# A change to a kernel

A Trainium2 kernel in Tile. Each change is traced through the code before it is run; then its result is given, and at the end why.

## The inputs

From the reference program:

~~~python
D_MODEL = 1024
BATCH = 1
SEQ = 4096
DEPTH = 1
DEC_BATCH = 8
DEC_SEQ = 8
PAST_LEN = 4096
PAGE_SIZE = 128
HEAD_DIM = 64
ATTN_HEADS = D_MODEL // 128
KV_HEADS = max(1, ATTN_HEADS // 4)
Q_PER_KV = ATTN_HEADS // KV_HEADS
ATTN_DIM = ATTN_HEADS * HEAD_DIM
KV_DIM = KV_HEADS * HEAD_DIM
WINDOW = 128
ATTN_BLOCK = WINDOW
MEM_HEADS = 4
MEM_DIM = MEM_HEADS * HEAD_DIM
N_MEM = 256
CONV_DIM = D_MODEL - ATTN_DIM - MEM_DIM
CONV_W = 3
CONV_BUF = CONV_W - 1
MIX_DIM = CONV_DIM + ATTN_DIM + MEM_DIM
IN_DIM = 4 * CONV_DIM + 2 * ATTN_DIM + 2 * KV_DIM + 2 * MEM_DIM
RMS_EPS = 1e-6
kernel_name = "hymba_conv_swa_sink_memxattn_step"
_drawn_inputs = setup_inputs
def setup_inputs(seed: int = 0) -> dict:
    key = jax.random.key(seed)
    ks = jax.random.split(key, 20)
    f32 = jnp.float32
    nrm = lambda k, shp, sc: jax.random.normal(k, shp, f32) * sc
    return {
        "x_prompt": nrm(ks[0], (BATCH, SEQ, D_MODEL), 1.0),
        "x_sample": nrm(ks[1], (DEC_BATCH, DEC_SEQ, D_MODEL), 1.0),
        "mem_prompt": nrm(ks[2], (BATCH, N_MEM, D_MODEL), 1.0),
        "cache_win_k": nrm(ks[3], (DEPTH, DEC_BATCH, WINDOW, KV_HEADS, HEAD_DIM), 1.0),
        "cache_win_v": nrm(ks[4], (DEPTH, DEC_BATCH, WINDOW, KV_HEADS, HEAD_DIM), 1.0),
        "state_conv": nrm(ks[5], (DEPTH, DEC_BATCH, CONV_BUF, CONV_DIM), 1.0),
        "cache_mem_k": nrm(ks[6], (DEPTH, DEC_BATCH, N_MEM, MEM_HEADS, HEAD_DIM), 1.0),
        "cache_mem_v": nrm(ks[7], (DEPTH, DEC_BATCH, N_MEM, MEM_HEADS, HEAD_DIM), 1.0),
        "norm_pre": 1.0 + nrm(ks[8], (DEPTH, D_MODEL), 0.05),
        "norm_post": 1.0 + nrm(ks[9], (DEPTH, D_MODEL), 0.05),
        "norm_mem": 1.0 + nrm(ks[10], (DEPTH, D_MODEL), 0.05),
        "w_in": nrm(ks[11], (DEPTH, D_MODEL, IN_DIM), D_MODEL ** -0.5),
        "conv_w": nrm(ks[12], (DEPTH, CONV_W, CONV_DIM), CONV_W ** -0.5),
        "attn_sinks": nrm(ks[13], (DEPTH, ATTN_HEADS), 0.5),
        "w_mem_kv": nrm(ks[14], (DEPTH, D_MODEL, 2 * MEM_DIM), D_MODEL ** -0.5),
        "w_out": nrm(ks[15], (DEPTH, MIX_DIM, D_MODEL), MIX_DIM ** -0.5),
    }
def setup_inputs(seed=0):
    import zlib
    import numpy as np
    out = dict(_drawn_inputs(seed))
    spreads = {}
    factors = {'attn_sinks': 8.0}
    for name, (base, spread) in spreads.items():
        noise = np.random.default_rng([zlib.crc32(name.encode()), seed]).standard_normal(out[name].shape)
        drawn = base * np.exp(spread * noise) if base else spread * noise
        out[name] = jnp.asarray(drawn.astype(out[name].dtype))
    for name, factor in factors.items():
        out[name] = (out[name] * factor).astype(out[name].dtype)
    return out
~~~

## The kernel

This version passes the check below. Parts that the changes do not touch are left out, as marked.

~~~python
from contextlib import ExitStack
import concourse.bass as bass
import concourse.tile as tile
from concourse import mybir
from concourse.masks import make_identity
from concourse._compat import with_exitstack
F32 = mybir.dt.float32
F32R = mybir.dt.float32r
U8 = mybir.dt.uint8
AF = mybir.ActivationFunctionType
ALU = mybir.AluOpType
AX = mybir.AxisListType
P = 128
D = 1024
KT = D // P
HD = 64
NS = 64
NB = 8
N0 = 256
NC = 384
NCH = 11
EPS = 1e-6
SCALE = 0.125
NEG = -3.0e38
def chunk_tokens(c):
    return N0 if c == 0 else NC
def chunk_start(c):
    return 0 if c == 0 else N0 + (c - 1) * NC
def f(ap):
    return ap.bitcast(F32)
@with_exitstack
def hybrid_layer(ctx: ExitStack, tc: tile.TileContext, a: dict):
    nc = tc.nc
    TE, V, S, G, DMA = nc.tensor, nc.vector, nc.scalar, nc.gpsimd, nc.sync
    const = ctx.enter_context(tc.tile_pool(name="const", bufs=1))
    wpool = ctx.enter_context(tc.tile_pool(name="wpool", bufs=12))
    rawpool = ctx.enter_context(tc.tile_pool(name="rawpool", bufs=2))
    tiny = ctx.enter_context(tc.tile_pool(name="tiny", bufs=4))
    ps = ctx.enter_context(tc.tile_pool(name="ps", bufs=1, space=bass.MemoryType.PSUM))
    proj = ctx.enter_context(ExitStack())
    hpool = proj.enter_context(tc.tile_pool(name="hpool", bufs=20, side="right"))
    xpool = proj.enter_context(tc.tile_pool(name="xpool", bufs=2, side="right"))
    def psum(tag, name):
        return ps.tile([P, 512], F32, tag=tag, name=name, bufs={"z": 3, "s": 2, "t": 2}.get(tag, 1))
    ident = const.tile([P, P], F32, name="ident")
    make_identity(nc, ident)
    ones = const.tile([P, 1], F32, name="ones")
    V.memset(ones, 1.0)
    mhalf = const.tile([P, 4], F32, name="mhalf")
    G.memset(mhalf, -0.5)
    gpre = const.tile([P, KT], F32, name="gpre")
    gmem = const.tile([P, KT], F32, name="gmem")
    convw = const.tile([P, 2, 3], F32, name="convw")
    sink = const.tile([P, 8], F32, name="sink")
    nsink = const.tile([P, 8], F32, name="nsink")
    wmask = const.tile([P, 2, P], U8, name="wmask")
    zs = const.tile([P, 14, NS], F32, name="zs")
    mix_s = const.tile([P, 8, NS], F32, name="mix_s")
    rowd = [tc.dram_tile([chunk_tokens(c) + (NS if c == 0 else 0)], F32, name=f"rowd{c}") for c in range(NCH)]
    mixd = [tc.dram_tile([P, 8, chunk_tokens(c)], F32, name=f"mixd{c}") for c in range(NCH)]
    def split(hi, lo, src, hi_engine=S):
        if hi_engine is S:
            S.copy(hi, src)
        else:
            hi_engine.tensor_copy(hi, src)
        V.tensor_tensor(lo, src, f(hi), op=ALU.subtract)
    def load_weight(src, name, rawpool=rawpool):
        w = wpool.tile([P, 2, 1024], F32R, tag="w", name=name)
        for i in range(2):
            cs = slice(512 * i, 512 * i + 512)
            raw = rawpool.tile([P, 512], F32, tag="raw", name=f"{name}r{i}")
            DMA.dma_start(raw, src[:, cs])
            split(w[:, 0, cs], w[:, 1, cs], raw)
        return w
    def prep_load(c, ph):
        ns = NS if c == 0 else 0
        n = ns + chunk_tokens(c)
        xh = []
        for half in range(2):
            t = xpool.tile([P, 4, NC], F32, tag="x", name=f"x{ph}_{c}_{half}")
            src = a["xt0"] if c == 0 else a["xt"][c - 1]
            DMA.dma_start(t[:, :, :n], src[:, 4 * half : 4 * half + 4, :])
            xh.append(t)
        return [xh[k // 4][:, k % 4, :n] for k in range(KT)]
    def col_blocks(c):
        if c == 0:
            return [(32, 0, NS), (0, NS, P), (1, NS + P, P)]
        return [(2 + 3 * (c - 1) + i, i * P, P) for i in range(3)]
    class Prep:
        def __init__(self, c, ph, sqpool=None):
            self.c, self.ph, self.sqpool = c, ph, sqpool
            self.n = (NS if c == 0 else 0) + chunk_tokens(c)
            self.h = []
        def load(self):
            self.x = prep_load(self.c, self.ph)
        def squares(self, ks):
            c, n, x, sqpool = self.c, self.n, self.x, self.sqpool
            for k in ks:
                if k == 0:
                    self.acc = sqpool.tile([P, NC], F32, tag="acc", name=f"acc{c}", bufs=1)
                    S.activation(self.acc[:, :n], x[k], AF.Square)
                else:
                    sq = sqpool.tile([P, NC], F32, tag="sq", name=f"sq{c}_{k}")
                    S.activation(sq[:, :n], x[k], AF.Square)
                    add = V if c == 0 else G
                    add.tensor_tensor(self.acc[:, :n], self.acc[:, :n], sq[:, :n], op=ALU.add)
        def stats(self):
            c = self.c
            ss = psum("z", f"ss{c}")
            blocks = [(off, P) for off in range(0, self.n, P)]
            for i, (off, w) in enumerate(blocks):
                TE.matmul(ss[:w, i : i + 1], self.acc[:, off : off + w], ones, start=True, stop=True)
            self.rms(None, blocks, ss)
        def rms(self, ss, blocks, whole=None):
            c = self.c
            ms = tiny.tile([P, 4], F32, tag="ms", name=f"ms{c}")
            r = tiny.tile([P, 4], F32, tag="r", name=f"r{c}", bufs=2)
            nb = self.n // P
            if whole is not None:
                V.tensor_scalar(ms[:, :nb], whole[:, :nb], 1.0 / D, EPS, op0=ALU.mult, op1=ALU.add)
            else:
                for i, (off, w) in enumerate(blocks):
                    V.tensor_scalar(ms[:w, i : i + 1], ss[i][:w, 0:1], 1.0 / D, EPS, op0=ALU.mult, op1=ALU.add)
            G.tensor_tensor(r[:, :nb], ms[:, :nb], mhalf[:, :nb], op=ALU.pow)
            if len(blocks) > nb:
                G.tensor_tensor(r[:NS, nb : nb + 1], ms[:NS, nb : nb + 1], mhalf[:NS, 0:1], op=ALU.pow)
            DMA.dma_start(rowd[c][self.n % P : self.n].rearrange("(b p) -> p b", p=P), r[:, : self.n // P],
                          allow_slow_non_contiguous=True)
            if c == 0:
                DMA.dma_start(rowd[c][0:NS].rearrange("(p b) -> p b", b=1), r[:NS, self.n // P : self.n // P + 1],
                              allow_slow_non_contiguous=True)
            self.r, self.blocks = r, blocks
        def spread(self):
            if self.c == 0 and self.sqpool is not None:
                self.rb = psum("s", f"rb{self.ph}_{self.c}")
                for i, (off, w) in enumerate(self.blocks):
                    TE.matmul(self.rb[:, off : off + w], self.r[:w, i : i + 1].to_broadcast([w, P]), ident[:w, :w], start=True, stop=True)
            else:
                self.rb = xpool.tile([P, NC], F32, tag="rb", name=f"rb{self.ph}_{self.c}", bufs=1)
                DMA.dma_start(self.rb[:, : self.n], rowd[self.c].partition_broadcast(P))
        def scale(self, ks):
            for k in ks:
                V.scalar_tensor_tensor(self.x[k], self.x[k], gpre[:, k : k + 1], self.rb[:, : self.n], op0=ALU.mult, op1=ALU.mult)
        def split(self, ks):
            n = self.n
            for k in ks:
                hi = hpool.tile([P, NC], F32R, tag="h", name=f"hi{self.ph}_{self.c}_{k}")
                lo = hpool.tile([P, NC], F32R, tag="h", name=f"lo{self.ph}_{self.c}_{k}")
                split(hi[:, :n], lo[:, :n], self.x[k])
                self.h.append((hi[:, :n], lo[:, :n]))
        def rest(self, sqpool):
            n = self.n
            blocks = [(off, P) for off in range(NS, n, P)] + [(0, NS)]
            ss = [psum("z", f"ss0_{i}") for i in range(len(blocks))]
            for k in range(KT):
                sq = sqpool.tile([P, NC], F32, tag="sq", name=f"sq0_{k}", bufs=4)
                if k % 2 == 0:
                    S.activation(sq[:, :n], self.x[k], AF.Square)
                else:
                    V.tensor_tensor(sq[:, :n], self.x[k], self.x[k], op=ALU.mult)
                for i, (off, w) in enumerate(blocks):
                    TE.matmul(ss[i][:w, 0:1], sq[:, off : off + w], ones, start=k == 0, stop=k == KT - 1)
            self.rms(ss, blocks)
            self.spread()
            for k in range(KT):
                self.scale([k])
                self.split([k])
    class Pipe:
        def __init__(self):
            self.waiting, self.new, self.first, self.second, self.third = [], [], [], [], []
        def add(self, unit):
            self.waiting.append(unit)
        def start(self):
            self.third, self.second = self.second, self.first
            for u in self.second:
                next(u)
            self.first, self.new = self.new, []
            if self.waiting:
                self.new = [self.waiting.pop(0)]
                next(self.new[0])
        def advance(self):
            for u in self.third:
                next(u, None)
            self.third = []
        def drain(self):
            while self.waiting or self.new or self.first or self.second or self.third:
                self.start()
                self.advance()
    def project(h, w, n, name, mid=None):
        z = psum("z", name)
        i = 0
        for k in range(KT):
            if k == KT // 2 and mid is not None:
                mid()
            whi = w[:, 0, k * P : (k + 1) * P]
            wlo = w[:, 1, k * P : (k + 1) * P]
            for l, r in ((whi, h[k][0]), (whi, h[k][1]), (wlo, h[k][0])):
                TE.matmul(z[:, :n], l, r, start=i == 0, stop=i == 3 * KT - 1)
                i += 1
        return z
    def silu_gate(dst, z, n):
        S.activation(dst, z[:, :n], AF.Tanh, scale=0.5)
        V.scalar_tensor_tensor(dst, dst, 1.0, z[:, :n], op0=ALU.add, op1=ALU.mult)
    def stack_q(q0, q1, z, n):
        S.copy(q0[0:64, :n], z[0:64, :n])
        S.copy(q1[64:128, :n], z[64:128, :n])
        V.tensor_tensor(q0[64:128, :n], z[0:64, :n], f(q0[0:64, :n]), op=ALU.subtract)
        V.tensor_tensor(q1[0:64, :n], z[64:128, :n], f(q1[64:128, :n]), op=ALU.subtract)
    with ExitStack() as px:
        cp = px.enter_context(tc.tile_pool(name="conv", bufs=2))
        sqp = px.enter_context(tc.tile_pool(name="sq", bufs=2))
        prep = Prep(0, "x", sqp)
        prep.load()
        with tc.tile_pool(name="first", bufs=12) as first:
            wx = [load_weight(a["w_in"][0], "wx0", first)]
            DMA.dma_start(gpre, a["gpre"])
            with tc.high_priority():
                prep.rest(first)
            wx += [load_weight(a["w_in"][i], f"wx{i}", first) for i in range(1, 12)]
            DMA.dma_start(convw, a["convw"])
            DMA.dma_start(gmem, a["gmem"])
            DMA.dma_start(sink, a["sinks"].partition_broadcast(P))
            V.tensor_scalar(nsink, sink, -1.0, None, op0=ALU.mult)
            wmf = first.tile([P, 2, P], F32, tag="raw", name="wmf")
            DMA.dma_start(wmf, a["wmask"])
            G.tensor_copy(wmask, wmf)
        kv = px.enter_context(tc.tile_pool(name="memkv", bufs=1))
        qp = px.enter_context(tc.tile_pool(name="xq", bufs=4))
        gp = px.enter_context(tc.tile_pool(name="xg", bufs=2))
        pp = px.enter_context(tc.tile_pool(name="xp", bufs=2))
        mk = kv.tile([P, 2, 4, 256], F32R, name="mk")
        mv = kv.tile([P, 2, 2, 4, HD], F32R, name="mv")
        def mem_kv():
            acc = [psum("s", f"mem_acc{m}") for m in range(2)]
            sacc = sqp.tile([P, NC], F32, tag="acc", name="msacc", bufs=1)
            for k in range(KT):
                xm = pp.tile([P, 256], F32, tag="p", name=f"xm{k}")
                DMA.dma_start(xm, a["memt"][:, k, :])
                wm = pp.tile([P, 512], F32, tag="pt", name=f"wm{k}", bufs=3)
                DMA.dma_start(wm, a["wmem"][:, k, :])
                if k == 0:
                    S.activation(sacc[:, :256], xm, AF.Square)
                else:
                    sq = sqp.tile([P, NC], F32, tag="sq", name=f"msq{k}")
                    S.activation(sq[:, :256], xm, AF.Square)
                    G.tensor_tensor(sacc[:, :256], sacc[:, :256], sq[:, :256], op=ALU.add)
                V.tensor_scalar(xm, xm, gmem[:, k : k + 1], None, op0=ALU.mult)
                for m in range(2):
                    TE.matmul(acc[m], xm[:, m * P : (m + 1) * P], wm, start=k == 0, stop=k == KT - 1)
            ss = psum("pv", "mem_ss")
            for m in range(2):
                TE.matmul(ss[:, m : m + 1], sacc[:, m * P : (m + 1) * P], ones, start=True, stop=True)
            for m in range(2):
                ms = tiny.tile([P, 4], F32, tag="ms", name=f"mms{m}")
                V.tensor_scalar(ms[:, 0:1], ss[:, m : m + 1], 1.0 / D, EPS, op0=ALU.mult, op1=ALU.add)
                rm = tiny.tile([P, 4], F32, tag="ms", name=f"mrm{m}")
                G.tensor_tensor(rm[:, 0:1], ms[:, 0:1], mhalf[:, 0:1], op=ALU.pow)
                o = pp.tile([P, 512], F32, tag="p", name=f"mkv{m}")
                V.tensor_scalar(o, acc[m], rm[:, 0:1], None, op0=ALU.mult)
                DMA.dma_start(a["o_memk"][m * P : (m + 1) * P, :], o[:, 0:256])
                DMA.dma_start(a["o_memv"][m * P : (m + 1) * P, :], o[:, 256:512])
                for j in range(2):
                    src = o[:, 256 + 128 * j : 384 + 128 * j].rearrange("p (h d) -> p h d", h=2)
                    split(mv[:, m, j, 0:4:3, :], mv[:, m, j, 1:3, :], src)
                t = psum("t", f"mkt{m}")
                for j in range(2):
                    TE.transpose(t[:, j * P : (j + 1) * P], o[:, j * P : (j + 1) * P], ident)
                for h in range(4):
                    j, r = h // 2, (h % 2) * 64
                    src = t[r : r + 64, j * P : (j + 1) * P]
                    for half in range(2):
                        S.copy(mk[half * 64 : half * 64 + 64, 0, h, m * P : (m + 1) * P], src)
                    for half in range(2):
                        V.tensor_tensor(mk[half * 64 : half * 64 + 64, 1, h, m * P : (m + 1) * P], src,
                                        f(mk[r : r + 64, 0, h, m * P : (m + 1) * P]), op=ALU.subtract)
        def xattn_unit(c, h, q, g, off0, nb):
            w = nb * P
            j, hh = h // 2, h % 2
            p = pp.tile([P, 3, 256], F32, tag="p", name=f"xp{c}_{h}")
            mx = tiny.tile([P, 4], F32, tag="mx", name=f"xmx{c}_{h}")
            nm = tiny.tile([P, 4], F32, tag="nm", name=f"xnm{c}_{h}")
            den = tiny.tile([P, 4], F32, tag="den", name=f"xden{c}_{h}")
            rd = tiny.tile([P, 4], F32, tag="rd", name=f"xrd{c}_{h}")
            for i0 in range(0, nb, 2):
                m = min(2, nb - i0)
                cs = slice(i0, i0 + m)
                s = psum("s", f"xs{c}_{h}_{i0}").rearrange("p (b k) -> p b k", b=2)
                for i in range(m):
                    o0 = off0 + (i0 + i) * P
                    for part in range(2):
                        TE.matmul(s[:, i, :], q[:, o0 : o0 + P], mk[:, part, h, :], start=part == 0, stop=part == 1)
                V.tensor_reduce(mx[:, cs], s[:, :m, :], axis=AX.X, op=ALU.max)
                V.tensor_scalar(nm[:, cs], mx[:, cs], -SCALE, None, op0=ALU.mult)
                for i in range(m):
                    S.activation(p[:, i0 + i, :], s[:, i, :], AF.Exp, bias=nm[:, i0 + i : i0 + i + 1], scale=SCALE,
                                 accum_out=den[:, i0 + i : i0 + i + 1])
            V.reciprocal(rd[:, :nb], den[:, :nb])
            for i in range(nb):
# ... lines 299 to 301 left out
            for kt in range(2):
                t = psum("t", f"xt{c}_{h}_{kt}")
                for i in range(nb):
                    TE.transpose(t[:, i * P : (i + 1) * P], p[:, i, kt * P : (kt + 1) * P], ident)
                pt = pp.tile([P, 2, NC], F32R, tag="pt", name=f"xpt{c}_{h}_{kt}", bufs=3)
                split(pt[:, 0, :w], pt[:, 1, :w], t[:, :w])
                pts.append(pt)
            yield 1
            o = psum("pv", f"xo{c}_{h}")
            for i, (kt, part) in enumerate(((0, 0), (0, 1), (1, 0), (1, 1))):
                TE.matmul(o[:, :w], mv[:, kt, j, 2 * hh : 2 * hh + 2, :].rearrange("p a d -> p (a d)"), pts[kt][:, part, :w],
                          start=i == 0, stop=i == 3)
            join(g[hh * 64 : hh * 64 + 64, j, off0 : off0 + w], o[:, :w], hh, f"{c}_{h}")
        def join(g, o, half, name):
            r, other = slice(half * 64, half * 64 + 64), slice(64 - half * 64, 128 - half * 64)
            tmp = cp.tile([P, NC], F32, tag="tmp", name=f"xtmp{name}", bufs=1)
            t = tmp[r, : o.shape[-1]]
            S.copy(t, o[other])
            V.tensor_tensor(t, o[r], t, op=ALU.add)
            G.tensor_tensor(g, g, t, op=ALU.mult)
        ub_prev = [None, None]
        def conv_stage(c, ct, h, n, ns):
            np_ = n - ns
            z_c = project(h, wx[4 * ct], n, f"zcc{c}_{ct}", pipe.start)
            ub = cp.tile([P, 2 + NC], F32, tag="ub", name=f"ub{c}_{ct}")
            S.copy(ub[:, 2 : 2 + np_], z_c[:, ns:n])
            if ns:
                us = cp.tile([P, NB, 10], F32, tag="us", name=f"us{ct}")
                S.copy(us[:, :, 2:10], z_c[:, :ns].rearrange("p (b t) -> p b t", b=NB))
                DMA.dma_start(us[:, :, 0:2], a["convst"][ct])
                V.memset(ub[:, 0:2], 0.0)
            else:
                V.tensor_copy(ub[:, 0:2], ub_prev[ct])
            yield
            z_h = project(h, wx[1 + 4 * ct], n, f"zch{c}_{ct}", pipe.start)
            V.tensor_tensor(ub[:, 2 : 2 + np_], z_h[:, ns:n], ub[:, 2 : 2 + np_], op=ALU.mult)
            acc = cp.tile([P, NC], F32, tag="cacc", name=f"cacc{c}_{ct}")
            parts = [(ub, acc[:, ns:n], np_, None)]
            if ns:
                V.tensor_tensor(us[:, :, 2:10], z_h[:, :ns].rearrange("p (b t) -> p b t", b=NB), us[:, :, 2:10], op=ALU.mult)
                parts.append((us, acc[:, :ns].rearrange("p (b t) -> p b t", b=NB), 8, 1))
                DMA.dma_start(a["o_convs"][ct], us[:, :, 8:10])
            ub_prev[ct] = tiny.tile([P, 2], F32, tag=f"tail{ct}", name=f"tail{c}_{ct}", bufs=2)
# ... lines 345 to 347 left out
            for u, dst, m, batched in parts:
                for i in range(3):
                    src = u[:, :, i : i + m] if batched else u[:, i : i + m]
                    if i == 0:
                        V.tensor_scalar(dst, src, convw[:, ct, 0:1], None, op0=ALU.mult)
                    else:
                        V.scalar_tensor_tensor(dst, src, convw[:, ct, i : i + 1], dst, op0=ALU.mult, op1=ALU.add)
            yield
            th = cp.tile([P, NC], F32, tag="th", name=f"cth{c}_{ct}")
# ... lines 357 to 359 left out
            V.scalar_tensor_tensor(th[:, :n], z_b[:, :n], 0.5, th[:, :n], op0=ALU.mult, op1=ALU.mult)
            G.tensor_tensor(acc[:, :n], acc[:, :n], th[:, :n], op=ALU.mult)
            DMA.dma_start(mixd[c][:, ct, :], acc[:, ns:n])
            if ns:
                V.tensor_copy(mix_s[:, ct, :], acc[:, :ns])
            yield
        pipe = Pipe()
        wait = []
        def gates(c, h, n, ns):
            g = gp.tile([P, 2, NC], F32, tag="g", name=f"xg{c}")
            for j in range(2):
                silu_gate(g[:, j, :n], project(h, wx[8 + j], n, f"zmg{c}_{j}", pipe.start), n)
                if j == 1 and ns:
                    V.tensor_copy(zs[:, 12:14, :], g[:, :, :ns])
                yield g
        def queries(c, h, n, ns, g):
            for j in range(2):
                z = project(h, wx[10 + j], n, f"zmq{c}_{j}", pipe.start)
                qs = []
                for i in range(2):
                    qs.append(qp.tile([P, NC], F32R, tag="q", name=f"xq{c}_{j}{i}"))
                stack_q(qs[0], qs[1], z, n)
                if ns:
                    S.copy(zs[:, 10 + j, :], z[:, :ns])
                for i in range(2):
                    pipe.add(xattn_unit(c, 2 * j + i, qs[i], g, ns, (n - ns) // P))
                yield
        def xc_slots(c, h, n, ns):
            def attn():
                for g in gates(c, h, n, ns):
                    yield
                for _ in queries(c, h, n, ns, g):
                    yield
                outs.append((c, g, ns, n))
            conv = [conv_stage(c, ct, h, n, ns) for ct in range(2)]
            order = {0: [conv[0], conv[1], attn()], 1: [conv[0], attn(), conv[1]]}.get(c, [attn(), conv[0], conv[1]])
            for stage in order:
                yield from stage
        outs = []
        for c in range(NCH):
            ns = NS if c == 0 else 0
            n = ns + chunk_tokens(c)
            nxt = Prep(c + 1, "x", sqp) if c + 1 < NCH else Prep(0, "w")
            for slot, _ in enumerate(xc_slots(c, prep.h, n, ns)):
                pipe.advance()
                if slot == 1:
                    nxt.load()
                if nxt.sqpool is not None:
                    if 2 <= slot <= 5:
                        nxt.squares([2 * (slot - 2), 2 * (slot - 2) + 1])
                    if slot == 6:
                        nxt.stats()
                if slot == 7:
                    nxt.spread()
                    if c == 0:
                        mem_kv()
                if slot in (8, 9):
                    nxt.scale(range(4 * (slot - 8), 4 * (slot - 8) + 4))
                if slot == 10:
                    nxt.split(range(KT))
            prep = nxt
            if c > 0:
                pipe.drain()
                for c_, g_, ns_, n_ in outs:
                    DMA.dma_start(mixd[c_][:, 2:4, :], g_[:, :, ns_:n_])
                outs.clear()
    ww = [load_weight(a["w_in"][12 + i], f"ww{i}") for i in range(10)]
    pw = ctx.enter_context(ExitStack())
    if True:
        kp = pw.enter_context(tc.tile_pool(name="wk", bufs=1))
        qp = pw.enter_context(tc.tile_pool(name="wq", bufs=8))
        gp = pw.enter_context(tc.tile_pool(name="wg", bufs=2))
        vp_ = pw.enter_context(tc.tile_pool(name="wv", bufs=7))
        pp = pw.enter_context(tc.tile_pool(name="wp", bufs=2))
        negs = kp.tile([P, 2, P], F32, name="negs")
# ... lines 435 to 437 left out
        def window_unit(b, off, boff, kvh, qs, kst, g, vt, vt_prev):
            first = b == 0
            sm = pp.tile([P, 4, P], F32, tag="sm", name=f"sm{b}_{kvh}")
            for half in range(2):
                s = psum("s", f"ws{b}_{kvh}_{half}")
                s3 = s.rearrange("p (h k) -> p h k", h=2)
                for hh in range(2):
                    for part in range(2):
                        TE.matmul(s3[:, hh, :], qs[2 * (2 * half + hh) + kvh][:, off : off + P],
                                  kst[:, 2 * kvh + part, boff : boff + 2 * P], start=part == 0, stop=part == 1)
                S.copy(sm[:, 2 * half : 2 * half + 2, :], s3[:, :, P : 2 * P])
                V.copy_predicated(sm[:, 2 * half : 2 * half + 2, :], wmask, negs if first else s3[:, :, 0:P])
            mx = tiny.tile([P, 4], F32, tag="mx", name=f"wmx{b}_{kvh}")
            V.tensor_reduce(mx, sm, axis=AX.X, op=ALU.max)
            nm = tiny.tile([P, 4], F32, tag="nm", name=f"wnm{b}_{kvh}")
            V.scalar_tensor_tensor(nm, mx, -SCALE, nsink[:, 4 * kvh : 4 * kvh + 4], op0=ALU.mult, op1=ALU.min)
            es = tiny.tile([P, 4], F32, tag="es", name=f"wes{b}_{kvh}")
            V.tensor_tensor(es, nm, sink[:, 4 * kvh : 4 * kvh + 4], op=ALU.add)
            S.activation(es, es, AF.Exp)
            den = tiny.tile([P, 4], F32, tag="den", name=f"wden{b}_{kvh}")
            for hh in range(4):
                S.activation(sm[:, hh, :], sm[:, hh, :], AF.Exp, bias=nm[:, hh : hh + 1], scale=SCALE,
                             accum_out=den[:, hh : hh + 1])
            V.tensor_tensor(den, den, es, op=ALU.add)
            rd = tiny.tile([P, 4], F32, tag="rd", name=f"wrd{b}_{kvh}")
# ... lines 463 to 465 left out
            yield 1
            t = psum("t", f"wt{b}_{kvh}")
            for hh in range(4):
                TE.transpose(t[:, hh * P : (hh + 1) * P], sm[:, hh, :], ident)
            pt = pp.tile([P, 2, 4, P], F32R, tag="pt", name=f"wpt{b}_{kvh}")
            t3 = t.rearrange("p (h q) -> p h q", h=4)
            split(pt[:, 0], pt[:, 1], t3)
            steps = []
            if not first:
                pv = pp.tile([P, 2, 4, P], F32R, tag="pv", name=f"wpv{b}_{kvh}")
# ... lines 476 to 483 left out
            yield 1
            o = psum("pv", f"wo{b}_{kvh}")
            for i, (l, r) in enumerate(steps):
                TE.matmul(o, l[:, 2 * kvh : 2 * kvh + 2, :].rearrange("p a d -> p (a d)"), r.rearrange("p h q -> p (h q)"),
                          start=i == 0, stop=i == len(steps) - 1)
            r, other = slice(kvh * 64, kvh * 64 + 64), slice(64 - kvh * 64, 128 - kvh * 64)
            tmp = pp.tile([P, 512], F32, tag="tmp", name=f"wtmp{b}_{kvh}")
            S.copy(tmp[r], o[other])
            V.tensor_tensor(tmp[r], o[r], tmp[r], op=ALU.add)
            G.tensor_tensor(g[r, :, off : off + P], g[r, :, off : off + P], tmp[r].rearrange("p (h q) -> p h q", h=4), op=ALU.mult)
        pipe = Pipe()
        done = None
        for c in range(NCH):
# ... lines 497 to 501 left out
            kst = wpool.tile([P, 2, 1024], F32R, tag="w", name=f"kst{c}").rearrange("p a (b k) -> p (a b) k", b=2)
# ... lines 503 to 509 left out
            for kvh in range(2):
                src = z[kvh * 64 : kvh * 64 + 64, ns:n]
                m = n - ns
                for half in range(2):
                    S.copy(kst[half * 64 : half * 64 + 64, 2 * kvh, P : P + m], src)
                for half in range(2):
                    V.tensor_tensor(kst[half * 64 : half * 64 + 64, 2 * kvh + 1, P : P + m], src,
                                    f(kst[kvh * 64 : kvh * 64 + 64, 2 * kvh, P : P + m]), op=ALU.subtract)
            if ns:
                S.copy(zs[:, 4, :], z[:, :ns])
            if last:
                kl = pp.tile([P, P], F32, tag="tmp", name="kl")
# ... lines 522 to 525 left out
            vT = pp.tile([P, NC], F32, tag="tmp", name=f"vT{c}")
# ... lines 527 to 533 left out
            g = gp.tile([P, 4, NC], F32, tag="g", name=f"wg{c}")
            for j in range(4):
# ... lines 536 to 538 left out
                if j == 0:
                    for b, off, w in col_blocks(c):
                        if w == P:
                            t = psum("t", f"vtp{b}")
                            TE.transpose(t[:, 0:P], vT[:, off : off + P], ident)
                            vt = vp_.tile([P, 4, HD], F32R, tag="v", name=f"vt{b}")
                            split(vt[:, 0:4:3, :], vt[:, 1:3, :], t[:, 0:P].rearrange("p (h d) -> p h d", h=2))
                            vts.append(vt)
                if j == 1 and nxt is not None:
                    nxt.load()
                    nxt.spread()
            if ns:
                V.tensor_copy(zs[:, 6:10, :], g[:, :, :ns])
            qs = []
            for j in range(4):
                if j == 3 and nxt is not None:
                    nxt.split(range(KT))
                z = project(h, ww[6 + j], n, f"zq{c}_{j}", pipe.start if j < 3 else None)
                q0 = qp.tile([P, NC], F32R, tag="q", name=f"wq{c}_{j}0")
                q1 = qp.tile([P, NC], F32R, tag="q", name=f"wq{c}_{j}1")
                stack_q(q0, q1, z, n)
                qs += [q0, q1]
                if ns:
                    S.copy(zs[:, j, :], z[:, :ns])
                if nxt is not None and j < 3:
                    nxt.scale([(0, 1, 2), (3, 4, 5), (6, 7)][j])
                if j < 3:
# ... lines 566 to 568 left out
                    if done is not None:
                        done()
            i = 0
            for b, off, w in col_blocks(c):
                if w == P:
                    for kvh in range(2):
                        pipe.add(window_unit(b, off, off - ns, kvh, qs, kst, g, vts[i], v_prev[0]))
                    v_prev[0] = vts[i]
                    i += 1
            def done(c=c, g=g, ns=ns, n=n):
                DMA.dma_start(mixd[c][:, 4:8, :], g[:, :, ns:n])
            prep = nxt
    proj.close()
    wo = [load_weight(a["w_out"][k], f"wo{k}") for k in range(KT)]
    if True:
        yp = ctx.enter_context(tc.tile_pool(name="yp", bufs=2, side="right"))
        yc = ctx.enter_context(tc.tile_pool(name="yc", bufs=1, side="right"))
        gpost = yc.tile([P, D], F32, name="gpost")
        DMA.dma_start(gpost, a["gpost"].partition_broadcast(P))
        def y_block(b, i, pipe=None):
            if b == 32:
                m, raw = NS, mix_s
                xsrc, dst = a["x_s"], a["o_ys"]
            else:
                m = P
                c = 0 if b < 2 else 1 + (b - 2) // 3
                off = b * P - chunk_start(c)
                raw = yp.tile([P, 8, P], F32, tag="mix", name=f"mix{b}")
                DMA.dma_start(raw, mixd[c][:, :, off : off + P])
                xsrc, dst = a["x_p"][b * P : (b + 1) * P, :], a["o_yp"][b * P : (b + 1) * P, :]
            xr = yp.tile([P, D], F32, tag="xr", name=f"xr{b}")
            DMA.dma_start(xr[:m], xsrc)
            hi = yp.tile([P, 8, P], F32R, tag="mhi", name=f"mhi{b}")
            lo = yp.tile([P, 8, P], F32R, tag="mlo", name=f"mlo{b}")
            split(hi[:, :, :m], lo[:, :, :m], raw)
            st = tiny.tile([P, 4], F32, tag="ms", name=f"yst{b}")
            y = []
            yn = yp.tile([P, D], F32, tag="yn", name=f"yn{b}")
            for half in range(2):
                acc = psum("z" if i < 6 or i % 2 == 0 else "s", f"y{b}_{half}")
                cs = slice(half * 512, half * 512 + 512)
                j = 0
                for k in range(KT):
                    if k == KT // 2 and pipe is not None:
                        pipe.start()
                    for l, r in ((hi, 0), (lo, 0), (hi, 1)):
                        TE.matmul(acc[:m], l[:, k, :m], wo[k][:, r, cs], start=j == 0, stop=j == 3 * KT - 1)
                        j += 1
                S.activation(yn[:m, cs], acc[:m], AF.Square, accum_out=st[:m, half : half + 1])
                y.append(acc)
                if pipe is not None:
                    pipe.advance()
            V.tensor_tensor(st[:m, 2:3], st[:m, 0:1], st[:m, 1:2], op=ALU.add)
            V.tensor_scalar(st[:m, 2:3], st[:m, 2:3], 1.0 / D, EPS, op0=ALU.mult, op1=ALU.add)
            G.tensor_tensor(st[:m, 3:4], st[:m, 2:3], mhalf[:m, 0:1], op=ALU.pow)
            for half in range(2):
                cs = slice(half * 512, half * 512 + 512)
                V.scalar_tensor_tensor(yn[:m, cs], y[half][:m], st[:m, 3:4], gpost[:m, cs], op0=ALU.mult, op1=ALU.mult)
                add = V if i == 32 else G
                add.tensor_tensor(yn[:m, cs], yn[:m, cs], xr[:m, cs], op=ALU.add)
                if i == 32:
                    DMA.dma_start(dst[:, cs], yn[:m, cs])
            if i < 32:
                DMA.dma_start(dst, yn[:m])
        def transpose_to(dst, srcs, name):
            t = psum("t", name)
            off = 0
            for s_, r in srcs:
                TE.transpose(t[:r, off : off + P], s_, ident)
                off += P
            S.copy(dst, t[: srcs[0][1], :off])
        def sample_mem(sp):
            km = sp.tile([P, 2, NB, 256], F32, name="skm")
            vm = sp.tile([P, 2, NB, 256], F32, name="svm")
# ... lines 643 to 645 left out
            qb = sp.tile([P, 2, NB, 32], F32, name="sqm")
            G.memset(qb, 0.0)
            for j in range(2):
                for hh in range(2):
                    r = slice(hh * 64, hh * 64 + 64)
                    V.tensor_copy(qb[r, j, :, (2 * j + hh) * 8 : (2 * j + hh) * 8 + 8],
                                  zs[r, 10 + j, :].rearrange("p (b t) -> p b t", b=NB))
            s = psum("s", "sms")
            s3 = s.rearrange("p (h k) -> p h k", h=2)
            for b in range(NB):
                rows = slice(32 * (b % 4), 32 * (b % 4) + 32)
                for j in range(2):
                    TE.matmul(s3[rows, b // 4, :], qb[:, j, b, :], km[:, j, b, :], start=j == 0, stop=j == 1,
                              tile_position=(0, 32 * (b % 4)))
            mx = tiny.tile([P, 4], F32, tag="mx", name="smmx")
            V.tensor_reduce(mx[:, 0:2], s3, axis=AX.X, op=ALU.max)
            nm = tiny.tile([P, 4], F32, tag="nm", name="smnm")
            V.tensor_scalar(nm[:, 0:2], mx[:, 0:2], -SCALE, None, op0=ALU.mult)
            den = tiny.tile([P, 4], F32, tag="den", name="smden")
            p = sp.tile([P, 2, 256], F32, name="smp")
            for i in range(2):
                S.activation(p[:, i, :], s3[:, i, :], AF.Exp, bias=nm[:, i : i + 1], scale=SCALE, accum_out=den[:, i : i + 1])
            rd = tiny.tile([P, 4], F32, tag="rd", name="smrd")
            V.reciprocal(rd[:, 0:2], den[:, 0:2])
            for i in range(2):
                V.tensor_scalar(p[:, i, :], p[:, i, :], rd[:, i : i + 1], None, op0=ALU.mult)
            pt = sp.tile([P, 2, 2, P], F32, name="smpt")
            transpose_to(pt.rearrange("p a b c -> p (a b c)"),
                         [(p[:, bh, kt * P : (kt + 1) * P], P) for kt in range(2) for bh in range(2)], "smt")
            o = psum("pv", "smo")
            o3 = o.rearrange("p (bh c) -> p bh c", bh=2)
            for b in range(NB):
                c0 = 32 * (b % 4)
                for kt in range(2):
                    TE.matmul(o3[c0 : c0 + 32, b // 4, :], pt[:, kt, b // 4, c0 : c0 + 32], vm[:, kt, b, :],
                              start=kt == 0, stop=kt == 1, tile_position=(0, c0))
            on = sp.tile([P, 2, 256], F32, name="smon")
# ... lines 683 to 694 left out
        def sample_window(sp):
            kc = sp.tile([P, NB, P], F32, name="skc")
            vc = sp.tile([P, NB, P], F32, name="svc")
            DMA.dma_start(kc, a["cwk"])
            DMA.dma_start(vc, a["cwv"])
            msk = sp.tile([P, 4, 192], U8, name="smask")
            neg = sp.tile([P, 4, 192], F32, name="sneg")
            DMA.dma_start(neg, a["smask"])
            G.tensor_copy(msk, neg)
            scol = sp.tile([P, 2], F32, name="scol")
# ... lines 705 to 707 left out
            qb = sp.tile([P, NB, 64], F32, name="sqw")
# ... lines 709 to 714 left out
            vn = sp.tile([64, P], F32, name="svn")
            transpose_to(vn, [(zs[:, 5, :], 64)], "svnt")
            sm = sp.tile([P, 4, 192], F32, name="ssm")
# ... lines 718 to 729 left out
            mx = tiny.tile([P, 4], F32, tag="mx", name="swmx")
            V.tensor_reduce(mx, sm, axis=AX.X, op=ALU.max)
            nm = tiny.tile([P, 4], F32, tag="nm", name="swnm")
            V.tensor_scalar(nm, mx, -SCALE, scol[:, 1:2], op0=ALU.mult, op1=ALU.min)
            es = tiny.tile([P, 4], F32, tag="es", name="swes")
            S.activation(es, nm, AF.Exp, bias=scol[:, 0:1])
            den = tiny.tile([P, 4], F32, tag="den", name="swden")
# ... lines 737 to 739 left out
            rd = tiny.tile([P, 4], F32, tag="rd", name="swrd")
# ... lines 741 to 743 left out
            pt = sp.tile([P, 4, P], F32, name="swpt")
            transpose_to(pt.rearrange("p a b -> p (a b)"), [(sm[:, i, 0:P], P) for i in range(4)], "swt0")
            ptn = sp.tile([64, 4, P], F32, name="swptn")
# ... lines 747 to 762 left out
        for i in range(33):
# ... lines 764 to 767 left out
            if i == 8:
                with tc.tile_pool(name="smem", bufs=1) as pool:
                    sample_mem(pool)
            if i == 12:
                with tc.tile_pool(name="swin", bufs=1) as pool:
                    sample_window(pool)
            y_block(i if i < 24 else (32 if i == 24 else i - 1), i, pipe if i < 5 else None)
_OUTS = {
# ... lines 776 to 779 left out
def _layout(np, i):
    x_p = i["x_prompt"][0]
    x_s = i["x_sample"].reshape(64, 1024)
    def tr(x):
        return x.T.reshape(8, 128, -1).transpose(1, 0, 2)
# ... lines 785 to 811 left out
    o["sinkcol"] = np.tile(np.repeat(i["attn_sinks"][0], 8), 2).reshape(128, 1)
# ... lines 813 to 831 left out
def kernel(**inputs):
# ... lines 833 to 840 left out
    for name, arr in lay.items():
        arrays[f"in_{name}"] = arr
        args[name] = nc.dram_tensor(f"in_{name}", arr.shape, _mybir.dt.from_np(arr.dtype), kind="ExternalInput").ap()
    for name, shape in _OUTS.items():
        args[name] = nc.dram_tensor(name, shape, _mybir.dt.float32, kind="ExternalOutput").ap()
# ... lines 846 to 850 left out
    def new_rows(i):
        return kn[:, i].reshape(2, 64, 8, 8).transpose(2, 3, 0, 1)
# ... lines 853 to 867 left out
~~~

## The check

Each version is built for the chip and then run in the instruction-level simulator with its race detector on. The run must end, and the outputs must be finite and agree with the reference within bounds. A version can fail by a data race, a semaphore race, a deadlock, NaN or inf, wrong values, a read of memory that it has not written, or a refusal by the build. The simulator fills memory that was never written with NaN and refuses most reads of bytes that still belong to an earlier tile. Tile gives a tile its slot at its first write; tiles of one tag take their slots in the order in which the code first writes them, while other ready work may be reordered; a deadlock over slots is found when the kernel is built.

## Change 1, to the kernel above

~~~diff
--- before.py
+++ after.py
@@ -38,8 +38,8 @@
     tiny = ctx.enter_context(tc.tile_pool(name="tiny", bufs=4))
     ps = ctx.enter_context(tc.tile_pool(name="ps", bufs=1, space=bass.MemoryType.PSUM))
     proj = ctx.enter_context(ExitStack())
+    xpool = proj.enter_context(tc.tile_pool(name="xpool", bufs=2, side="right"))
     hpool = proj.enter_context(tc.tile_pool(name="hpool", bufs=20, side="right"))
-    xpool = proj.enter_context(tc.tile_pool(name="xpool", bufs=2, side="right"))
     def psum(tag, name):
         return ps.tile([P, 512], F32, tag=tag, name=name, bufs={"z": 3, "s": 2, "t": 2}.get(tag, 1))
     ident = const.tile([P, P], F32, name="ident")
@@ -148,23 +148,22 @@
                 lo = hpool.tile([P, NC], F32R, tag="h", name=f"lo{self.ph}_{self.c}_{k}")
                 split(hi[:, :n], lo[:, :n], self.x[k])
                 self.h.append((hi[:, :n], lo[:, :n]))
-        def rest(self, sqpool):
-            n = self.n
-            blocks = [(off, P) for off in range(NS, n, P)] + [(0, NS)]
-            ss = [psum("z", f"ss0_{i}") for i in range(len(blocks))]
-            for k in range(KT):
-                sq = sqpool.tile([P, NC], F32, tag="sq", name=f"sq0_{k}", bufs=4)
-                if k % 2 == 0:
-                    S.activation(sq[:, :n], self.x[k], AF.Square)
-                else:
-                    V.tensor_tensor(sq[:, :n], self.x[k], self.x[k], op=ALU.mult)
-                for i, (off, w) in enumerate(blocks):
-                    TE.matmul(ss[i][:w, 0:1], sq[:, off : off + w], ones, start=k == 0, stop=k == KT - 1)
-            self.rms(ss, blocks)
+        def rest(self):
+            blocks = [(off, P) for off in range(NS, self.n, P)] + [(0, NS)]
+            ss = tiny.tile([P, 4], F32, tag="ss0", name="ss0", bufs=1)
+            for i, (off, w) in enumerate(blocks):
+                S.activation(self.nat[i][:w], self.nat[i][:w], AF.Square, accum_out=ss[:w, i : i + 1])
+            self.rms([ss[:, i : i + 1] for i in range(len(blocks))], blocks)
             self.spread()
             for k in range(KT):
                 self.scale([k])
                 self.split([k])
+        def load_rows(self, pool):
+            self.nat = []
+            for i, src in enumerate((a["x_p"][0:P, :], a["x_p"][P : 2 * P, :], a["x_s"])):
+                t = pool.tile([P, D], F32, tag="nat", name=f"nat{i}", bufs=3)
+                DMA.dma_start(t[: src.shape[0]], src)
+                self.nat.append(t)
     class Pipe:
         def __init__(self):
             self.waiting, self.new, self.first, self.second, self.third = [], [], [], [], []
@@ -210,12 +209,13 @@
         cp = px.enter_context(tc.tile_pool(name="conv", bufs=2))
         sqp = px.enter_context(tc.tile_pool(name="sq", bufs=2))
         prep = Prep(0, "x", sqp)
-        prep.load()
         with tc.tile_pool(name="first", bufs=12) as first:
+            prep.load_rows(first)
+            prep.load()
+            DMA.dma_start(gpre, a["gpre"])
             wx = [load_weight(a["w_in"][0], "wx0", first)]
-            DMA.dma_start(gpre, a["gpre"])
             with tc.high_priority():
-                prep.rest(first)
+                prep.rest()
             wx += [load_weight(a["w_in"][i], f"wx{i}", first) for i in range(1, 12)]
             DMA.dma_start(convw, a["convw"])
             DMA.dma_start(gmem, a["gmem"])
@@ -232,7 +232,7 @@
         mv = kv.tile([P, 2, 2, 4, HD], F32R, name="mv")
         def mem_kv():
             acc = [psum("s", f"mem_acc{m}") for m in range(2)]
-            sacc = sqp.tile([P, NC], F32, tag="acc", name="msacc", bufs=1)
+            sacc = cp.tile([P, NC], F32, tag="tmp", name="msacc", bufs=1)
             for k in range(KT):
                 xm = pp.tile([P, 256], F32, tag="p", name=f"xm{k}")
                 DMA.dma_start(xm, a["memt"][:, k, :])
@@ -404,6 +404,8 @@
                 pipe.advance()
                 if slot == 1:
                     nxt.load()
+                if slot == 4 and c == 0:
+                    mem_kv()
                 if nxt.sqpool is not None:
                     if 2 <= slot <= 5:
                         nxt.squares([2 * (slot - 2), 2 * (slot - 2) + 1])
@@ -411,8 +413,6 @@
                         nxt.stats()
                 if slot == 7:
                     nxt.spread()
-                    if c == 0:
-                        mem_kv()
                 if slot in (8, 9):
                     nxt.scale(range(4 * (slot - 8), 4 * (slot - 8) + 4))
                 if slot == 10:
@@ -581,11 +581,12 @@
     proj.close()
     wo = [load_weight(a["w_out"][k], f"wo{k}") for k in range(KT)]
     if True:
-        yp = ctx.enter_context(tc.tile_pool(name="yp", bufs=2, side="right"))
+        yps = [ctx.enter_context(tc.tile_pool(name=f"yp{i}", bufs=1, side="right")) for i in range(2)]
         yc = ctx.enter_context(tc.tile_pool(name="yc", bufs=1, side="right"))
         gpost = yc.tile([P, D], F32, name="gpost")
         DMA.dma_start(gpost, a["gpost"].partition_broadcast(P))
         def y_block(b, i, pipe=None):
+            yp = yps[i % 2]
             if b == 32:
                 m, raw = NS, mix_s
                 xsrc, dst = a["x_s"], a["o_ys"]
@@ -596,11 +597,11 @@
                 raw = yp.tile([P, 8, P], F32, tag="mix", name=f"mix{b}")
                 DMA.dma_start(raw, mixd[c][:, :, off : off + P])
                 xsrc, dst = a["x_p"][b * P : (b + 1) * P, :], a["o_yp"][b * P : (b + 1) * P, :]
-            xr = yp.tile([P, D], F32, tag="xr", name=f"xr{b}")
-            DMA.dma_start(xr[:m], xsrc)
             hi = yp.tile([P, 8, P], F32R, tag="mhi", name=f"mhi{b}")
             lo = yp.tile([P, 8, P], F32R, tag="mlo", name=f"mlo{b}")
             split(hi[:, :, :m], lo[:, :, :m], raw)
+            xr = yp.tile([P, D], F32, tag="xr", name=f"xr{b}")
+            DMA.dma_start(xr[:m], xsrc)
             st = tiny.tile([P, 4], F32, tag="ms", name=f"yst{b}")
             y = []
             yn = yp.tile([P, D], F32, tag="yn", name=f"yn{b}")
~~~

### Trace

1. Hunks in order, no judgement.
- Pools: `xpool` now opens before `hpool`, both `side="right"`, both inside `proj`.
- `rest`: no `sq` tiles, no three `z` PSUM banks, no `ones` matmuls. New: `ss` in `tiny` (tag `ss0`, bufs 1), in-place Square with `accum_out`, and `load_rows` with `nat` [128,1024] bufs 3.
- Start: `load_rows(first)`, `prep.load()`, gpre and weight DMAs reordered.
- `sacc`: from `sqp` tag `acc` to `cp` tag `tmp`.
- `mem_kv()`: from slot 7 to slot 4 of chunk 0.
- `yp` bufs 2 becomes `yps`, two pools of bufs 1, picked by `i % 2`.
- `xr` tile and DMA move below the split.

2. Pool order. Does anything depend on which lies outermost? Both belong to `proj`, and `proj.close()` unwinds them in reverse order of opening, before `yps` and `yc` open on the same side. Tiles are reached by handle only. The later right-side tiles overlay these bytes, and Tile orders them behind the releases of the old tiles. Closed.

3. Row statistics, indices. Chunk 0: `n` = 64 + 256 = 320. `blocks` = [(64,128), (192,128), (0,64)]. `load_rows` gives nat0 = prompt rows 0..127, nat1 = 128..255, nat2 = `a["x_s"]`.
Block 0 covers columns 64..191. `S.copy(ub[:, 2 : 2 + np_], z_c[:, ns:n])` treats columns from 64 as prompt tokens from 0, so nat0 matches. Block 1 matches nat1, and block 2 (columns 0..63) matches the sample rows.
Is the sample row order that of the columns? `_layout` is partly left out. `y_block` multiplies `mix_s` columns into output rows and adds `xr` rows from `a["x_s"]`, so rows and columns share one token order. `x_p` and `x_s` are also the residual inputs, hence unnormalised. Each row holds 1024 features, so the free-axis sum of squares is the same quantity as the removed partition reduction.

4. Row statistics, written bytes. `DMA.dma_start(t[: src.shape[0]], src)` writes 128, 128 and 64 partitions. The Square reads `[:w]` with w = 128, 128, 64. `ss[:w, i : i + 1]` receives columns 0 and 1 on 128 partitions, column 2 on 64.
`rms` gets three [P,1] views and reads `ss[i][:w, 0:1]`, which is the same extent. Then `nb` = 2, pow reads `ms[:, :2]`, fully written, and the third column is read on `:NS` only. `spread` uses `self.r[:w, i : i + 1]`, with w = 64 for i = 2. No unwritten partition is read.

5. Operand legality. ScalarE reads and writes SBUF, and the accumulator output is part of ACTIVATE. It works in place at identical addresses. VectorE now reads the sum from SBUF instead of PSUM; GpSimd sees only SBUF tiles. The raw rows in `nat` are destroyed, but nothing reads them again. `self.x` comes from separate `xt0` loads, so scaling it no longer has earlier square readers to wait for.

6. High priority. Could `rest` run before its data or block on slots? Its inputs are `nat` (three slots, three tiles), `x` (two slots, two halves) and `gpre`, whose DMAs are in the code before it. `rb` takes one `s` bank with no earlier user. The 16 hi/lo tiles fit the 20 `h` slots. wx0's two raw tiles have 12 slots. No cycle forms. Cross-engine semaphores come from Tile's tracked accesses.

7. Space in `first`: raw 12 x 2048 = 24576, nat 3 x 4096 = 12288, total 36864. The pools that replace it hold mk 8192, mv 4096, xq 6144, xg 6144, xp 6144 + 9216 = 39936, so the peak is the later phase. Its sum with 32-byte rounding: const 6624, wpool 98304, rawpool 4096, tiny about 992 including `ss0`, hpool 30720, xpool 13824, conv 11456, sq 4608, plus 39936 = 210560. Against about 208 KiB it fits.

8. Later phases gain only the 32 bytes of `ss0`. Window phase: 110016 + 44544 + wk 1024 + wq 12288 + wg 12288 + wv 7168 + wp 24576 = 211904. Output phase with the window pools open: 110016 + 57344 + yp 40960 + gpost 4096 = 212416, which leaves about 400. `yps` totals 2 x 20480, equal to the old pool. Left-out lines may add a little that cannot be counted; the printed sum stays inside.

9. `mem_kv` at slot 4. Is the `acc` tag the hazard? `nxt.squares` first writes `acc1` at slot 2, and `stats` reads it at slot 6. With bufs 1, a memory accumulator in that tag at slot 4 would need a slot whose release lies later. The hunk puts `sacc` in `cp` tag `tmp`. The printed `tmp` user there is `join`, reached only from `xattn_unit`; units are added by `queries`, the last stage in chunk 0. So `tmp` is free at slot 4, and `sacc` is released after the two `mem_ss` matmuls. Both have shape [P,384]. This closes on `order = {0: [conv[0], conv[1], attn()]`.

10. Other resources at slot 4. `sq` (2 slots) alternates between next-chunk squares and `msq`, each consumed by one add. PSUM: `mem_acc0/1` take both `s` banks; the earlier holder `rbx_0` is released by the scales in `rest`, and no unit holds `s` yet. `pv` and `t` have no holder either. The conv projections use `z`, which `mem_kv` never touches. Bank total stays 3 + 2 + 2 + 1 = 8, and simultaneous groups are in separate banks; the two `mem_ss` columns are single start/stop matmuls that accumulate nothing.

11. Does `mem_kv` have its inputs, and do its readers still follow? `gmem` is loaded before the loop, and `mhalf`, `ones`, `ident` sit in const. `mk` and `mv` are read only by units, created after slot 4. `tiny` tag `ms` has four slots; mms0, mrm0, mms1, mrm1 now precede `ms1` of slot 6, each freed by its reader. Next-chunk squares and spread keep their own chain through `rowd[1]`.

12. Output pools. Trips: i=0 uses yp0, i=1 yp1, i=2 yp0 after block 0's tiles release. For `mix`, trip 2 waits on split 0; `xr` on the GpSimd add of trip 0; `yn` on its output DMA. None of these waits on trip 2. At i=24, b=32, `mix_s` replaces the mix tile and yp0's mix slot is skipped; i=26 takes it after trip 22. The last, i=32, uses yp0 after i=30. No printed line outside `y_block` names `yp`; `sample_mem`, `sample_window` and the loop head are partly left out.

13. `xr` move. The SP queue still sees the mix load then the xr load, and the first read of `xr` is the add at the end. `hi`, `lo` and `xr` have different tags, so no order within a tag changes.

14. Forecast: the printed lines lead to no fault. The riskiest new access is the `sacc` slot beside the live `acc1`, closed by `cp.tile([P, NC], F32, tag="tmp"`. Next is the column-to-row match of `ss`, closed by the order of `blocks` against `load_rows`. Remaining doubt lies in tight space and left-out lines.

Verdict before the run: it passes the check (chance of passing: 88 in 100).

### Result

The version passed the check.

## Why change 1 passed

A near version deadlocked:

~~~text
DeadlockException: Deadlock detected!
Tile msacc_497 (needed by I-502, InstActivation from kernel.py::242) is waiting for a slot of tag 'acc' of pool 'sq' (bufs=1); all of that tag's slots are held by acc1_424.
Tile xm2_516 (needed by I-517, InstDMACopy from kernel.py::238) is waiting for a slot of tag 'p' of pool 'xp' (bufs=2); all of that tag's slots are held by xm0_498, xm1_506.
Tile wm3_528 (needed by I-529, InstDMACopy from kernel.py::240) is waiting for a slot of tag 'pt' of pool 'xp' (bufs=3); all of that tag's slots are held by wm0_500, wm1_508, wm2_518.
[cut]
~~~

From that version to this one:

~~~diff
--- before.py
+++ after.py
@@ -233,5 +233,5 @@
         def mem_kv():
             acc = [psum("s", f"mem_acc{m}") for m in range(2)]
-            sacc = sqp.tile([P, NC], F32, tag="acc", name="msacc", bufs=1)
+            sacc = cp.tile([P, NC], F32, tag="tmp", name="msacc", bufs=1)
             for k in range(KT):
                 xm = pp.tile([P, 256], F32, tag="p", name=f"xm{k}")
~~~

Moving `mem_kv()` to `if slot == 4 and c == 0:` puts it in the middle of the next chunk's square sum. `acc1` is first written at slot 2, gets its last adds at slot 5 and is read by `stats` at slot 6. Its tag `acc` in pool `sq` has one slot.

The near version asked for `msacc` in that same tag, and the build reported `msacc_497` waiting for a slot held by `acc1_424`. Likely the circle closes through tag `sq`: the `msq` tiles come first in the code and can be released only after their adds into `sacc`, while the later `sq1_k` tiles that `acc1` still needs queue behind them. The cut message does not print that link. The waits of `xm2` and `wm3` follow, since the square of `xm0` needs `sacc`.

The line that differs, `sacc = cp.tile([P, NC], F32, tag="tmp", name="msacc", bufs=1)`, takes a slot whose printed user is `join`. `join` runs only in units that `queries` adds, and chunk 0's order puts `attn()` after both conv stages.

The rule is in the check's text and the message: a tile waits for a slot of its tag, and first writes follow code order. The kernel before the change kept `msacc` in `acc` safely because `mem_kv()` stood at slot 7, after `stats`.

On a chip. No chip run of this version is shown, and a pass in the simulator leaves that open.

The trace in hindsight. The forecast was right. Step 9 decided it: it placed `acc1` from slot 2 to slot 6, saw that a second `acc` tile at slot 4 would need a later release, and closed on `tmp` with chunk 0's stage order. Step 10 named the two `sq` slots but did not follow them as the link that would close the circle.

Step 11 is false in "read only by units": `mem_kv` itself reads `mk` through `f(mk[r : r + 64, 0, h, ...])`, and `split` reads the high half of `mv`.

The sums recount to 210560, 211904 and 212416, the last about 400 below the limit of about 212,800; the build settles that space suffices. The token match in step 3 leaned on left-out `_layout`, and step 12 on a partly left-out loop; the pass settles both for the simulator.

To carry over. When a block of code moves earlier, into the span between another tile's first write and its last read, check each tag the block shares with that tile's chain. In a tag with bufs=1, the moved tile waits for a release that may itself stand behind the block.
